# A change to a kernel

A Trainium2 kernel in raw Bass. Each change is traced through the code before it is run; then its result is given, and at the end why.

## The inputs

From the reference program:

~~~python
D_MODEL = 1024
BATCH = 1
SEQ = 256
DEPTH = 2
HEAD_DIM = 64
NSA_HEADS = 8
NSA_KV_HEADS = 2
NSA_GROUP = NSA_HEADS // NSA_KV_HEADS
NSA_WIDTH = NSA_HEADS * HEAD_DIM
KV_WIDTH = NSA_KV_HEADS * HEAD_DIM
CMP_LEN = 32
CMP_STRIDE = 16
CMP_HIDDEN = 2 * HEAD_DIM
SEL_BLOCK = 64
N_SELECT = 16
WINDOW = 512
Q_BLOCK = 128
MASK_VALUE = -1e30
SEL_FORCE = 1e6
CONV_WIDTH = 256
CONV_K = 3
HGRN_HEADS = 4
HGRN_WIDTH = HGRN_HEADS * HEAD_DIM
HGRN_CHUNK = 64
LB_FLOOR = 1e-30
MIX_WIDTH = NSA_WIDTH + CONV_WIDTH + HGRN_WIDTH
ROPE_THETA = 10000.0
MEM_LEN = 256
CROSS_HEADS = 4
CROSS_WIDTH = CROSS_HEADS * HEAD_DIM
N_GROUPS = 4
EXPERTS_PER_GROUP = 8
N_EXPERTS = N_GROUPS * EXPERTS_PER_GROUP
EXPERT_TOP_K = 2
D_EXPERT = 512
RMS_EPS = 1e-6
IN_SIZES = (NSA_WIDTH, KV_WIDTH, KV_WIDTH, KV_WIDTH, KV_WIDTH, KV_WIDTH, KV_WIDTH, NSA_HEADS * 3,
            CONV_WIDTH, CONV_WIDTH, CONV_WIDTH, HGRN_WIDTH, HGRN_WIDTH, HGRN_WIDTH, HGRN_WIDTH)
IN_WIDTH = sum(IN_SIZES)
def setup_inputs(seed: int = 0) -> dict:
    key = jax.random.key(seed)
    ks = jax.random.split(key, 24)
    f32 = jnp.float32
    def nrm(k, shape, scale):
        return jax.random.normal(k, shape, f32) * scale
    def gain(k, shape):
        return 1.0 + 0.1 * jax.random.normal(k, shape, f32)
    D = D_MODEL
    return {
        'x': nrm(ks[0], (BATCH, SEQ, D), 1.0),
        'mem': nrm(ks[1], (BATCH, MEM_LEN, D), 1.0),
        'w_in': nrm(ks[2], (DEPTH, D, IN_WIDTH), D ** -0.5),
        'conv_w': nrm(ks[3], (DEPTH, CONV_K, CONV_WIDTH), CONV_K ** -0.5),
        'cmp_pe': nrm(ks[4], (DEPTH, 2, CMP_LEN, HEAD_DIM), 0.02),
        'cmp_w1': nrm(ks[5], (DEPTH, 2, CMP_LEN * HEAD_DIM, CMP_HIDDEN), (CMP_LEN * HEAD_DIM) ** -0.5),
        'cmp_w2': nrm(ks[6], (DEPTH, 2, CMP_HIDDEN, HEAD_DIM), CMP_HIDDEN ** -0.5),
        'hgrn_lb_logits': nrm(ks[7], (DEPTH, HGRN_WIDTH), 1.0),
        'hgrn_norm': gain(ks[8], (DEPTH, HGRN_WIDTH)),
        'w_out': nrm(ks[9], (DEPTH, MIX_WIDTH, D), MIX_WIDTH ** -0.5),
        'cross_wq': nrm(ks[10], (DEPTH, D, CROSS_WIDTH), D ** -0.5),
        'cross_wkv': nrm(ks[11], (DEPTH, D, 2 * CROSS_WIDTH), D ** -0.5),
        'cross_wo': nrm(ks[12], (DEPTH, CROSS_WIDTH, D), CROSS_WIDTH ** -0.5),
        'router_group_w': nrm(ks[13], (DEPTH, D, N_GROUPS), D ** -0.5),
        'router_group_b': nrm(ks[14], (DEPTH, N_GROUPS), 0.01),
        'router_expert_w': nrm(ks[15], (DEPTH, D, N_EXPERTS), D ** -0.5),
        'router_expert_b': nrm(ks[16], (DEPTH, N_EXPERTS), 0.01),
        'expert_w_gate_up': nrm(ks[17], (DEPTH, N_EXPERTS, D, 2 * D_EXPERT), D ** -0.5),
        'expert_w_down': nrm(ks[18], (DEPTH, N_EXPERTS, D_EXPERT, D), D_EXPERT ** -0.5),
        'norm_mix': gain(ks[19], (DEPTH, D)),
        'norm_cross': gain(ks[20], (DEPTH, D)),
        'norm_mem': gain(ks[21], (DEPTH, D)),
        'norm_ffn': gain(ks[22], (DEPTH, D)),
        'norm_final': gain(ks[23], (D,)),
    }
def setup_inputs(seed=0):
    import zlib
    import numpy as np
    out = dict(_drawn_inputs(seed))
    spreads = {}
    factors = {'cmp_pe': 2.998, 'router_group_b': 4.522}
    for name, (base, spread) in spreads.items():
        noise = np.random.default_rng([zlib.crc32(name.encode()), seed]).standard_normal(out[name].shape)
        drawn = base * np.exp(spread * noise) if base else spread * noise
        out[name] = jnp.asarray(drawn.astype(out[name].dtype))
    for name, factor in factors.items():
        out[name] = (out[name] * factor).astype(out[name].dtype)
    return out
~~~

## The kernel

This version passes the check below. Parts that the changes do not touch are left out, as marked.

~~~python
from contextlib import ExitStack
import concourse.bass as bass
from concourse import mybir
F32 = mybir.dt.float32
BF16 = mybir.dt.bfloat16
U8 = mybir.dt.uint8
I32 = mybir.dt.int32
ALU = mybir.AluOpType
ACT = mybir.ActivationFunctionType
AX = mybir.AxisListType.X
P = 128
D = 1024
EPS = 1e-6
LB_FLOOR = 1e-30
# ... lines 15 to 24 left out
HALVES = [1, 2, 4, 8, 16, 32, 64]
GROUPS = [(br, tt, i, n) for tt, heads in enumerate((((0, 4),), ((0, 2), (2, 2)))) for br in ("sel", "win")
          for i, n in heads]
NN = len(GROUPS)
GROUPS += [("cross", tt, 0, 2) for tt in range(2)]
NG = len(GROUPS)
USES = {
    0: ["xT1", "dg_0", "lv1_0", "lv2_0", "lv4_0", "lv8_0", "cc", "lv16_0", "lv32_0", "ch", "lv64_0", "off_0",
# ... lines 33 to 45 stand in the diff
N_UNITS = 12
# ... lines 47 to 53 stand in the diff
def flat(ap):
    names = "abc"[:len(ap.shape) - 1]
    return ap if len(names) == 1 else ap.rearrange(f"p {' '.join(names)} -> p ({' '.join(names)})")
def hymba(nc, L, x, mem, w_units, w_gu, w_dn, norm_final,
          params, lb_logits, consts, masks, out):
    T = 256
    DEPTH = L
    E = w_gu.shape[1]
    PAIRS = E // 2
    MAXP = T // SLOTS
    NPAR = params.shape[2]
    ctx = ExitStack()
    with ctx:
        def sb(name, shape, dt=F32):
            return ctx.enter_context(nc.sbuf_tensor(name, shape, dt))
        def sem(name):
            return ctx.enter_context(nc.semaphore(name))
        banks = [ctx.enter_context(nc.psum_tensor(f"bank{b}", [P, 512], F32)) for b in range(8)]
        h = sb("h", [P, 2, 1024])
        memT = sb("memT", [P, 8, 256])
        xnT = sb("xnT", [P, 8, 256])
        xhat = sb("xhat", [P, 2, 1024])
        cst = sb("cst", [P, consts.shape[1]])
        cbf = sb("cbf", [P, 544], BF16)
        chosen_b = sb("chosen_b", [P, 2, 32], BF16)
        lvmask = sb("lvmask", [P, 8, 128], U8)
        par = sb("par", [P, DEPTH, NPAR])
        lb_in = sb("lb_in", [P, DEPTH, 2])
        lbf = sb("lbf", [P, DEPTH, 2])
        oml = sb("oml", [P, DEPTH, 2])
        small = sb("small", [P, 254])
# ... lines 85 to 89 left out
        ring = sb("ring", [P, 3, 4096])
        share = sb("share", [P, 12288])
        rest = sb("rest", [P, 4352])
        ident = cst[:, 0:128]
        perm = cst[:, 128:256]
        tri = cst[:, 256:384]
        ones = cst[:, 384:512]
# ... lines 97 to 119 left out
        def two(ap):
            return ap.rearrange("p (c t) -> p c t", c=2)
# ... lines 122 to 125 left out
        f_, q_, k_ = two(f_b), two(q_b), two(k_b)
        qt_b, kt_b = [qt0_b, qt1_b], [kt0_b, kt1_b]
        qt, kt = [two(qt0_b), two(qt1_b)], [two(kt0_b), two(kt1_b)]
        a01 = share[:, 4608:5632].rearrange("p (n h t) -> p n h t", n=4, h=2)
        A_ = [t.rearrange("p (h t) -> p h t", h=4) for t in (a0_b, a1_b, ao_b)]
        hi_ = two(hi_b)
        qraw = qraw_b.rearrange("p (i t) -> p i t", i=GRP)
        qrot = qrot_b.rearrange("p (i t) -> p i t", i=GRP)
        kraw, krot = two(kraw_b), two(krot_b)
        v_of = {"sel": two(vv[:, 0:256]), "win": two(vv[:, 256:512])}
        vblk = vblk_b.rearrange("p (i c) -> p i c", i=GRP)
        mask_in = rest[:, 0:1024].rearrange("p (m t) -> p m t", m=8)
# ... lines 138 to 143 stand in the diff
        mem_raw = two(share[:, 0:2048])
        mem_sq = two(share[:, 2048:4096])
        (cvb_b, cvc_b, cvh_b, cvy_b) = cut(rest[:, 0:2048], [512] * 4)
        cv_b, cv_c, cv_h, cv_y = two(cvb_b), two(cvc_b), two(cvh_b), two(cvy_b)
        cv_u = two(rest[:, 2048:2048 + 516])
        memk, memv, cq = [two(rest[:, 2564 + 512 * n:3076 + 512 * n]) for n in range(3)]
        coT = cv_b
        flatx = xnT[:, :, :].rearrange("p k t -> p (k t)")
        def probs(n):
            if n < NN:
                return probs_b if n % 2 else probs_a
            return flatx[:, 0:1024] if n % 2 else rest[:, 1024:2048]
        def pT_of(n):
            return pT if n < NN else flatx[:, 1024:2048]
# ... lines 158 to 161 left out
        cvw = sb("cvw", [P, 6])
        (ssq, rs, hsum, hrs, lbt, cmx, csum, crr) = cut(small[:, 0:92], [2, 2, 8, 8, 24, 16, 16, 16])
# ... lines 164 to 169 stand in the diff
        xg = xg_b.rearrange("p (k s) -> p k s", k=8)
        pm = pm_b.rearrange("p (t e s) -> p t e s", t=2, e=BLOCKS)
# ... lines 172 to 195 left out
        filled = [sem(f"bank{b}_filled") for b in range(8)]
        drained = [sem(f"bank{b}_drained") for b in range(8)]
        efilled_of = [[sem(f"ebank{b}_filled_{l}") for b in range(8)] for l in range(DEPTH)]
        edrained_of = [[sem(f"ebank{b}_drained_{l}") for b in range(8)] for l in range(DEPTH)]
        dloaded = [sem(f"dense{s}_loaded") for s in range(3)]
        eloaded_of = [[sem(f"expert{s}_loaded_{l}") for s in range(6)] for l in range(DEPTH)]
        odd_loaded_of = [[sem(f"odd_expert{s}_loaded_{l}") for s in range(3)] for l in range(DEPTH)]
        vloaded = sem("memory_value_weights_loaded")
        small_read_of = [sem(f"smaller_first_rows_read_{l}") for l in range(DEPTH)]
        half_read_of = [sem(f"gate_up_first_rows_read_{l}") for l in range(DEPTH)]
        events = {}
        def ev(name):
            of = name[0:2] if name in LEVELS_Q or name in LEVELS_K else name
            if of not in events:
                events[of] = sem(of)
            return events[of]
        def nth(name, l):
            for order in (LEVELS_Q, LEVELS_K):
                if name in order:
# ... lines 215 to 221 stand in the diff
        dve_step, pool_step, setup_step = sem("dve_step"), sem("pool_step"), sem("setup_step")
        stepped_of = [sem(f"ranks_stepped_{l}") for l in range(DEPTH)]
        onehot_of = [sem(f"onehot_ready_{l}") for l in range(DEPTH)]
        pg_of = [sem(f"gated_onehot_ready_{l}") for l in range(DEPTH)]
        class Chain:
            def __init__(self, eng, semaphore, base, steps, apart=False):
                self.apart = apart
                self.eng, self.sem, self.base, self.n, self.steps = eng, semaphore, base, 0, steps
            def link(self, ins):
                self.n += 1
                ins.then_inc(self.sem, 1)
                self.eng.wait_ge(self.sem, self.base + self.n)
                if self.apart:
                    alone(self.eng)
            def close(self):
                assert self.n == self.steps, (str(self.sem), self.n, self.steps)
        def alone(eng):
            eng.nop(nofuse=True)
        def bank_free(eng, l, use):
            b, n = PLACE[use]
            eng.wait_ge(drained[b], l * len(USES[b]) + (n + 1))
            return banks[b]
        def bank_done(ins, use):
            ins.then_inc(filled[PLACE[use][0]], 1)
        def bank_full(eng, l, use):
            b, n = PLACE[use]
            eng.wait_ge(filled[b], l * len(USES[b]) + (n + 1))
            return banks[b]
        def bank_drained(ins, use):
            ins.then_inc(drained[PLACE[use][0]], 1)
        def wait_drained(eng, l, use):
            b, n = PLACE[use]
            eng.wait_ge(drained[b], l * len(USES[b]) + (n + 2))
        def unit_view(s, n, c):
            return dense[:, s, 0:n * c].rearrange("p (k c) -> p k c", k=n)
# ... lines 257 to 269 left out
            return slot_of(s), w_dn[l, e] if part == 2 else w_gu[l, e, part]
        block = ctx.enter_context(nc.Block())
# ... lines 272 to 280 stand in the diff
                efilled, half_read, small_read = efilled_of[l], half_read_of[l], small_read_of[l]
                eloaded, odd_loaded = eloaded_of[l], odd_loaded_of[l]
                def load_unit(u):
                    s = u % 3
                    if u >= 3:
                        bank_full(sp, l, LAST_USE[u - 3])
# ... lines 287 to 354 left out
                it = sp.snap(odd_reg, min_val=1, max_val=MAXP * PAIRS)
                other_rows(PAIRS - 1, True, it)
# ... lines 357 to 363 stand in the diff
            sp.wait_ge(s_out, 16)
        @block.tensor
        def _(pe):
# ... lines 367 to 379 stand in the diff
                half_read, small_read = half_read_of[l], small_read_of[l]
                onehot_ready, pg_ready = onehot_of[l], pg_of[l]
                def wait(name):
                    pe.wait_ge(ev(name), nth(name, l))
# ... lines 384 to 386 left out
                def project_T(out_ap, lhsT_of, src, rhs_cols=slice(0, 256)):
                    for k in range(8):
                        ins = mm(out_ap, lhsT_of(k), src[:, k, rhs_cols], k == 0, k == 7)
                    return ins
# ... lines 391 to 394 left out
                def two_T(use, unit, c0, src):
                    bk = bank_free(pe, l, use)
                    for c in range(2):
                        ins = project_T(bk[:, c * 256:(c + 1) * 256],
                                        lambda k: unit[:, k, c0 + c * P:c0 + (c + 1) * P], src)
                    bank_done(ins, use)
                def two_N(use, unit, c0, c1, src):
# ... lines 402 to 405 left out
                    bank_done(ins, use)
                def turn(prefix, stage, tt, rows=xhat):
                    wait(f"xhat{tt}_{stage}" if rows is xhat else f"h{tt}_{stage}")
                    for j in range(2):
                        bk = bank_free(pe, l, f"{prefix}T{tt * 2 + j}")
                        for d in range(4):
                            k = 4 * j + d
                            ins = pe.transpose(bk[:, d * P:(d + 1) * P], rows[:, tt, k * P:(k + 1) * P], ident)
                        bank_done(ins, f"{prefix}T{tt * 2 + j}")
                if l:
                    for b in (0, 1):
# ... lines 417 to 436 stand in the diff
                    for n in range(4):
                        cols = slice((n // 2) * P, (n // 2 + 1) * P)
                        for half in range(2):
                            ch = slice(half * HD, (half + 1) * HD)
                            ins = mm(bks[half][:, n * P:(n + 1) * P], kk[ch, n % 2, cols], qq[ch, n % 2, cols],
                                     True, True)
                            if n == 3:
                                bank_done(ins, f"{name}_{half}")
# ... lines 445 to 550 left out
                def values(n):
                    wait_drained(pe, l, f"t{n}_0")
# ... lines 553 to 683 left out
                def cross_query(tt):
# ... lines 685 to 687 left out
                    for c in range(2):
                        ins = project_T(bk[:, c * P:(c + 1) * P], lambda k: wq_v[:, k, c * P:(c + 1) * P], xnT,
                                        slice(tt * P, (tt + 1) * P))
                    bank_done(ins, f"cq{tt}")
                def memory_values(tt):
                    w = wkv_v.rearrange("p (k c) -> p k c", k=8)
                    return project_N(banks[7][:, tt * 256:(tt + 1) * 256], w, 0, 256, memG_ring, tt)
                def cross_out(tt):
                    settled(f"xo{tt}")
                    for n in range(2):
                        use = f"co{2 * tt + n}"
                        bank_free(pe, l, use)
                        out_proj(use, 0, 2, 1, coT, tt, lambda k: wo_v[:, k, n * 512:(n + 1) * 512])
# ... lines 701 to 707 stand in the diff
                cross_query(0)
                bank_done(memory_values(1), "memv")
                settled("cq0")
                scores(NN)
                turn("y", "cross", 1)
                cross_query(1)
                turn_probs(NN)
                settled("cq1", "memv")
                scores(NN + 1)
                bank_free(pe, l, "xo0")
                values(NN)
# ... lines 719 to 761 left out
                def pair(t, odd, slot_of):
# ... lines 763 to 825 left out
                    for tt in range(2):
                        for n in range(2):
                            b = (6 if tt == 0 else 4) + n
                            mm(banks[b][:, 0:512], pgT[:, tt * P:(tt + 1) * P], ys[:, n * 512:(n + 1) * 512],
# ... lines 830 to 833 left out
                n_pairs = npass * PAIRS
        @block.scalar
# ... lines 836 to 849 stand in the diff
                def wait(name):
                    act.wait_ge(ev(name), nth(name, l))
                def drain(use, pairs):
                    bk = bank_full(act, l, use)
                    for out_ap, part, scale in pairs:
                        ins = copy(out_ap, part(bk), scale)
                    return ins
                def squares(stage, tt):
                    return act.activation(xhat[:, tt, :], h[:, tt, :], ACT.Square, accum_out=ssq[:, tt:tt + 1])
                def scale(stage):
                    act.activation(xhat[:, 0, :], h[:, 0, :], ACT.Identity,
                                   scale=rs[:, 0:1]).then_inc(ev("xhat0_" + stage), 1)
# ... lines 862 to 867 left out
                def turned(prefix, gain, tt):
                    bk = bank_full(act, l, f"{prefix}T{2 * tt + 1}")
                    alone(act)
                    for d in range(4):
                        ins = act.activation(xnT[:, 4 + d, tt * P:(tt + 1) * P], bk[:, d * P:(d + 1) * P],
                                             ACT.Identity, scale=pcol(l, gain + 4 + d, 1))
# ... lines 874 to 891 stand in the diff
                bank_drained(drain("ksvs", [(kraw[:, 0, :], lambda b: b[:, 0:256], 1.0),
                                            (vv[:, 0:256], lambda b: b[:, 256:512], 1.0)]), "ksvs")
                bank_drained(drain("q0", [(qraw_b[:, 0:512], whole, 1.0)]), "q0")
                bank_drained(drain("q1", [(qraw_b[:, 512:1024], whole, 1.0)]), "q1")
                bk = bank_full(act, l, "cmph")
                act.activation(cmp_e, bk[:, 0:P], ACT.Exp, scale=-1.0).then_inc(ev("cmp_e"), 1)
                bk = bank_full(act, l, "hidT")
                copy(flat(cmp_hk[:, :, :]), bk[:, 0:64])
                hid_v = bk[:, 64:128].rearrange("p (v c) -> p v c", v=KV)[:, :, 0:NCMP]
                for i in range(GRP):
                    ins = copy(cmp_hv[:, i, :].rearrange("p (v c) -> p v c", v=KV), hid_v)
                bank_drained(ins, "hidT")
                bank_drained(drain("kw", [(kraw[:, 1, :], lambda b: b[:, 0:256], 1.0)]), "kw")
# ... lines 905 to 907 left out
                bank_drained(act.activation(gate[:, :, :], b3[:, :, P:152], ACT.Exp, scale=-1.0), "vwgl")
                def exps(n):
# ... lines 910 to 912 left out
                    for v in range(2):
                        bk = banks[PLACE[f"s{n}_{v}"][0]]
                        for j in range(nh):
                            at = v * 512 + j * nk
                            s = v * nh + j
                            ins = act.activation(probs(n)[:, at:at + nk], bk[:, j * nk:(j + 1) * nk], ACT.Exp,
                                                 bias=att_nb[n % 2][:, s:s + 1], scale=HD ** -0.5,
                                                 accum_out=att_sum[n % 2][:, s:s + 1])
                        bank_drained(ins, f"s{n}_{v}")
                def keep_pT(n):
                    bank_drained(drain(f"t{n}_0", [(pT_of(n)[:, 0:512], whole, 1.0)]), f"t{n}_0")
# ... lines 924 to 927 left out
                bank_drained(drain("cb", [(cvb_b, whole, 1.0)]), "cb")
                bank_drained(drain("cmp_t", [(cmpPT, lambda b: b[:, 0:256], 1.0)]), "cmp_t")
                exps(1)
                keep_pT(0)
                bank_drained(drain("cc", [(cvc_b, whole, 1.0)]), "cc")
# ... lines 933 to 936 left out
                bank_drained(copy(hgr_b, whole(bk)), "hg")
                wait("o_tile0")
                copy(mixT[:, 0:2, 0:P], two(banks[6][:, 0:512])[:, :, 0:P]).then_inc(ev("mix0_heads01"), 1)
                exps(3)
                keep_pT(2)
                bank_drained(drain("ch", [(cvh_b, whole, 1.0)]), "ch")
                exps(4)
                keep_pT(3)
                for half in range(2):
                    use = f"off_{half}"
                    ao = A_[2].rearrange("p (c h) t -> p c h t", h=2)[:, :, half, :]
                    bank_drained(drain(use, [(ao, lambda b: two(b[:, 0:256]), 1.0)]), use)
                bank_drained(drain("hi", [(hi_b, whole, 1.0)]), "hi")
# ... lines 950 to 952 left out
                act.activation(kt0_b, whole(bk), ACT.Square).then_inc(ev("o_squares"), 1)
                keep_pT(5)
                bank_drained(drain("o6", [(mixT[:, 0:2, P:256], lambda b: two(b[:, 0:512])[:, :, P:256], 1.0)]), "o6")
                bk = bank_full(act, l, "hot")
# ... lines 957 to 959 left out
                bank_drained(ins, "hot")
                def keep_queries(tt):
                    bank_drained(drain(f"cq{tt}", [(cq[:, :, tt * P:(tt + 1) * P], lambda b: two(b[:, 0:256]), 1.0)]),
                                 f"cq{tt}")
                norm("cross", 0)
# ... lines 965 to 971 stand in the diff
                keep_pT(NN)
                exps(NN + 1)
                keep_pT(NN + 1)
                bank_drained(drain("xo1", [(coT[:, :, P:256], lambda b: two(b[:, 0:256]), 1.0)]), "xo1")
# ... lines 976 to 979 left out
                for tt in range(2):
                    wait(f"rstd{tt}_ffn")
                    act.activation(xhat[:, tt, :], h[:, tt, :], ACT.Identity,
                                   scale=rs[:, tt:tt + 1]).then_inc(ev(f"xhat{tt}_ffn"), 1)
                wait("route_in")
                act.activation(rexp[:, :, 0:5], rlog[:, :, 0:5], ACT.Exp).then_inc(ev("route_exp"), 1)
# ... lines 986 to 988 left out
                with act.Fori(0, npass * PAIRS) as t:
                    it = t
                    act.wait_ge(efilled[2], it + 1)
                    act.activation(sgate[UP, 0:512], banks[2][0:HD, 0:512], ACT.Silu).then_inc(edrained[2], 1)
                    act.wait_ge(efilled[3], it + 1)
                    act.activation(sgate[UP, 512:768], banks[3][0:HD, 0:256], ACT.Silu).then_inc(edrained[3], 1)
                    act.wait_ge(efilled[6], it * 2 + 1)
                    act.activation(ht_b, banks[6][:, 0:384], ACT.Copy).then_inc(edrained[6], 1)
                    act.wait_ge(efilled[4], it * 2 + 1)
                    act.activation(ys[0:HD, 0:512], banks[4][0:HD, 0:512], ACT.Copy).then_inc(edrained[4], 1)
                    act.wait_ge(efilled[5], it * 2 + 1)
                    for q in (0, 2):
                        ins = act.activation(ys[2 * SLOTS:3 * SLOTS, q * 256:(q + 1) * 256],
                                             banks[5][q * SLOTS:(q + 1) * SLOTS, 0:256], ACT.Copy)
                    ins.then_inc(edrained[5], 1)
                n_pairs = npass * PAIRS
            act.wait_ge(ev("h_mix"), DEPTH + 1)
            for tt in range(2):
                ins = act.activation(xhat[:, tt, :], h[:, tt, :], ACT.Square, accum_out=ssq[:, tt:tt + 1])
            ins.then_inc(ev("squares_final"), 1)
            act.wait_ge(ev("rstd_final"), 1)
            act.activation(xhat[:, 0, :], h[:, 0, :], ACT.Identity, scale=rs[:, 0:1]).then_inc(ev("xhat0_final"), 1)
        @block.gpsimd
        def _(pool):
# ... lines 1013 to 1023 stand in the diff
            for l in range(DEPTH):
                chain = Chain(pool, pool_step, l * POOL_STEPS, POOL_STEPS, apart=True)
                def wait(name):
                    pool.wait_ge(ev(name), nth(name, l))
                    alone(pool)
# ... lines 1029 to 1032 left out
                chain.link(pool.memset(cv_u[:, :, 0:2], 0.0))
                chain.link(pool.memset(g_b, 1.0))
                chain.link(pool.memset(a0_b, 0.0))
# ... lines 1036 to 1043 stand in the diff
                    return halves(g_b, L)[:, :, 0, :]
                wait("f_ready")
                tot_at = {}
# ... lines 1047 to 1055 left out
                for L in HALVES[1:] + [128]:
# ... lines 1057 to 1067 left out
                    if L == 4:
                        wait_drained(pool, l, "q0")
                        wait_drained(pool, l, "q1")
                        tt_(qrot, qraw, cos.unsqueeze(1).broadcast_to([P, GRP, 256]), ALU.mult).then_inc(ev("q_cos"), 1)
                    if L == 8:
                        wait_drained(pool, l, "ksvs")
                        wait_drained(pool, l, "kw")
                        tt_(krot, kraw, cos.unsqueeze(1).broadcast_to([P, 2, 256]), ALU.mult).then_inc(ev("k_cos"), 1)
# ... lines 1076 to 1089 left out
                tt_(flat(mixT[:, 4:6, :]), cvy_b, cvb_b, ALU.mult).then_inc(ev("conv_done"), 1)
                chain.close()
                if l + 1 < DEPTH:
                    pool.wait_ge(pg_of[l], 2)
                    alone(pool)
                    gained(xnT[:, :, :], l + 1).then_inc(ev("memG"), 1)
        @block.vector
        def _(dve):
            V = dve
            MUL, ADD, SUB, MAX, MIN, EQ, GT, LT = (ALU.mult, ALU.add, ALU.subtract, ALU.max, ALU.min, ALU.is_equal,
                                                   ALU.is_gt, ALU.is_lt)
            setup = Chain(dve, setup_step, 0, None)
            def bc(ap, *shape):
                return ap.broadcast_to([P, *shape])
            def inverse_root(link, y, squares, scale):
                n = y.shape[1]
                x, t = root_x[:, 0:n], root_t[:, 0:n]
                link(V.tensor_scalar(x, squares, scale, EPS, MUL, ADD))
                link(V.tensor_scalar(t.bitcast(I32), x.bitcast(I32), 1, None, ALU.logical_shift_right))
                link(V.tensor_scalar(y.bitcast(I32), t.bitcast(I32), -1.0, float(0x5F3759DF), MUL, ADD))
                for step in range(3):
                    link(V.tensor_tensor(t, y, y, MUL))
                    link(V.scalar_tensor_tensor(t, t, -0.5, x, MUL, MUL))
                    ins = V.scalar_tensor_tensor(y, t, 1.5, y, ADD, MUL)
# ... lines 1114 to 1154 stand in the diff
                chain = Chain(dve, dve_step, l * DVE_STEPS, DVE_STEPS)
                link = chain.link
                def wait(name):
                    dve.wait_ge(ev(name), nth(name, l))
# ... lines 1159 to 1161 left out
                def norm(stage, tt):
                    wait(f"squares{tt}_{stage}")
                    own(f"rstd{tt}_{stage}", inverse_root(link, rs[:, tt:tt + 1], ssq[:, tt:tt + 1], 1.0 / D))
# ... lines 1165 to 1167 left out
                def turned(prefix, gain, tt):
                    bk = bank_full(dve, l, f"{prefix}T{2 * tt}")
                    g = bc(pcol(l, gain, 4).unsqueeze(2), 4, P)
                    bank_drained(V.tensor_tensor(xnT[:, 0:4, tt * P:(tt + 1) * P],
                                                 bk[:, 0:512].rearrange("p (d t) -> p d t", d=4), g, MUL),
                                 f"{prefix}T{2 * tt}")
                def add_out(prefix, stage, tt):
                    for n in range(2):
                        use = f"{prefix}{tt * 2 + n}"
                        bk = bank_full(dve, l, use)
                        hh = h[:, tt, n * 512:(n + 1) * 512]
                        bank_drained(V.tensor_tensor(hh, hh, bk[:, 0:512], ADD), use)
# ... lines 1180 to 1182 left out
                def done(name, col):
                    V.memset(scratch[:, col:col + 1], 0.0).then_inc(ev(name), 1)
                done("h_mix", 25)
                wait("squares_mix")
                own("rstd_mix", inverse_root(link, rs, ssq, 1.0 / D))
# ... lines 1188 to 1193 stand in the diff
                link(V.scalar_tensor_tensor(k_b, f_b, 1e37, tmp, MIN, MUL))
                for c in range(2):
                    ins = V.tensor_scalar(f_[:, c, :], two(tmp)[:, c, :], oml[:, l, c:c + 1], lbf[:, l, c:c + 1],
                                          MUL, ADD)
                own("f_ready", ins)
# ... lines 1199 to 1204 stand in the diff
                    if L == 1:
                        wait("tot2")
                    if L < 128:
                        ff = f_b.rearrange("p (n s u) -> p n s u", s=2, u=L)
                        link(V.tensor_tensor(ff[:, :, 1, :], ff[:, :, 1, :],
                                             bc(ff[:, :, 0, L - 1:L], 256 // L, L), MUL))
                def level_mask(name, m):
                    for half in range(2):
                        use = f"{name}_{half}"
                        bk = bank_full(dve, l, use)
# ... lines 1215 to 1217 left out
                        bank_drained(V.copy_predicated(a01[:, :, half, :], bc(lvmask[:, m, :].unsqueeze(1), 4, P),
                                                       bk[:, 0:512].rearrange("p (n t) -> p n t", n=4)), use)
                prev_level = {"lv1": "dg"} | {f"lv{2 * L}": f"lv{L}" for L in HALVES[:-1]}
                def rotate(use, rot, name, last):
                    bk = bank_full(dve, l, use)
                    s = bc(sin.unsqueeze(1), 2, 256)
                    bank_drained(V.tensor_tensor(two(tmp), two(bk[:, 0:512]), s, MUL), use)
# ... lines 1225 to 1240 left out
                def normalise(n):
# ... lines 1242 to 1251 left out
                    V.tensor_tensor(pp, pp, bc(r.unsqueeze(2), 2 * nh, 512 // nh), MUL).then_inc(ev("p_scaled"), 1)
                def keep_pT(n):
                    bk = bank_full(dve, l, f"t{n}_1")
                    bank_drained(V.tensor_copy(pT_of(n)[:, 512:1024], bk[:, 0:512]), f"t{n}_1")
# ... lines 1256 to 1267 left out
                bank_drained(ins, "ckv")
# ... lines 1269 to 1275 left out
                bank_drained(V.memset(scratch[:, 26:27], 0.0), "cmph")
# ... lines 1277 to 1282 left out
                wait_drained(dve, l, "vwgl")
# ... lines 1284 to 1288 left out
                bank_drained(V.tensor_tensor(
# ... lines 1290 to 1297 left out
                for v in range(KV):
# ... lines 1299 to 1301 left out
                    bank_drained(V.tensor_tensor(cp4[:, :, v, :], sc,
# ... lines 1303 to 1321 left out
                V.tensor_tensor(cp, cp, bc(crr.unsqueeze(2), 16, NCMP), MUL).then_inc(ev("cmp_p"), 1)
# ... lines 1323 to 1334 left out
                V.tensor_copy(mixT[:, 2:4, 0:P], two(banks[7][:, 0:512])[:, :, 0:P]).then_inc(ev("mix0_heads23"), 1)
# ... lines 1336 to 1356 left out
                bank_drained(V.tensor_tensor(o_, bk[:, 0:512].rearrange("p (g e) -> p g e", e=HD),
                                             bc(hrs.unsqueeze(2), 8, HD), MUL), "av")
                wait_drained(dve, l, "av")
# ... lines 1360 to 1362 left out
                bank_drained(V.tensor_copy(mixT[:, 2:4, P:256], two(bk[:, 0:512])[:, :, P:256]), "o7")
# ... lines 1364 to 1374 left out
                bank_drained(V.tensor_copy(coT[:, :, 0:P], two(bk[:, 0:256])), "xo0")
# ... lines 1376 to 1389 left out
                bank_drained(ins, "rt")
# ... lines 1391 to 1406 left out
                V.tensor_tensor(chosen_b[:, :, :], r_o1, r_o2, ADD).then_inc(ev("chosen"), 1)
                V.tensor_tensor(rlog[:, :, 0:4], lg, bc(r_mg.unsqueeze(2), 2, 4), SUB)
                V.tensor_tensor(rlog[:, :, 4], r_e2, r_e1, SUB).then_inc(ev("route_in"), 1)
# ... lines 1410 to 1435 left out
                bank_drained(V.tensor_copy(r_cnt, bk[:, 2 * E:3 * E]), "pos")
# ... lines 1437 to 1473 left out
                with dve.Fori(0, npass * PAIRS) as t:
# ... lines 1475 to 1489 left out
                    V.tensor_copy(pgT, banks[7][0:ROWS, 0:256]).then_inc(edrained[7], 1)
                    dve.wait_ge(efilled[4], it * 2 + 1)
                    V.tensor_copy(ys[0:HD, 512:1024], banks[4][UP, 0:512]).then_inc(edrained[4], 1)
# ... lines 1493 to 1497 left out
                    for tt in range(2):
                        for n in range(2):
# ... lines 1500 to 1502 left out
                            V.tensor_tensor(hh, hh, banks[b][:, 0:512], ADD).then_inc(edrained[b], 1)
# ... lines 1504 to 1507 left out
            V.memset(scratch[:, 31:32], 0.0).then_inc(ev("h_mix"), 1)
            dve.wait_ge(s_gain, 16)
            dve.wait_ge(ev("squares_final"), 1)
            inverse_root(setup.link, rs, ssq, 1.0 / D).then_inc(ev("rstd_final"), 1)
# ... lines 1512 to 1516 left out
            V.memset(scratch[:, 32:33], 0.0).then_inc(ev("out_ready"), 1)
def constants():
# ... lines 1519 to 1542 left out
    masks = [s == t] + [(s // (2 * L) == t // (2 * L)) & (s % (2 * L) < L) & (t % (2 * L) >= L) for L in HALVES]
    return f, np.concatenate([np.stack(masks, 1).reshape(P, -1), bf], axis=1).astype(np.float32)
def kernel(**inputs):
# ... lines 1546 to 1550 left out
    L = a["w_in"].shape[0]
# ... lines 1552 to 1559 left out
    params = _np.concatenate([
# ... lines 1561 to 1584 left out
    f, masks = constants()
# ... lines 1586 to 1600 left out
~~~

## The check

Each version is built for the chip and then run in the instruction-level simulator with its race detector on. The run must end, and the outputs must be finite and agree with the reference within bounds. A version can fail by a data race, a semaphore race, a deadlock, NaN or inf, wrong values, a read of memory that it has not written, or a refusal by the build. The simulator fills memory that was never written with NaN and refuses most reads of bytes that still belong to an earlier tile.

## Change 1, to the kernel above

~~~diff
--- before.py
+++ after.py
@@ -33,13 +33,13 @@
         "wo0", "wo2", "yT0", "cq0", "yT2", "co0", "co2", "zT2"],
     1: ["xT2", "dg_1", "lv1_1", "lv2_1", "lv4_1", "cb", "lv8_1", "lv16_1", "hg", "lv32_1", "lv64_1", "off_1", "hi",
         "wo1", "wo3", "yT1", "yT3", "cq1", "co1", "co3", "zT3", "pos"],
-    2: ["memk", "xT3", "cmph", "vwgl", "cmp_s_0"] + [f"s{n}_0" for n in range(NN)] + ["av"]
+    2: ["xT3", "rsrow", "cmph", "vwgl", "cmp_s_0"] + [f"s{n}_0" for n in range(NN)] + ["av"]
        + [f"s{n}_0" for n in range(NN, NG)],
     3: ["xT0", "hf", "ksvs", "cmpo", "cmp_s_1"] + [f"s{n}_1" for n in range(NG)],
     4: ["hq", "hidT", "rk", "cmp_t"] + [f"t{n}_0" for n in range(NG)] + ["zT0"],
     5: ["ckv", "rq0"] + [f"t{n}_1" for n in range(NN)] + ["hot"] + [f"t{n}_1" for n in range(NN, NG)] + ["zT1"],
     6: ["q0", "rq1", "o6", "xo0", "rt"],
-    7: ["q1", "kw", "o7", "memv", "xo1"],
+    7: ["memk", "q1", "kw", "o7", "memv", "xo1"],
 }
 PLACE = {name: (b, n) for b, names in USES.items() for n, name in enumerate(names)}
 DVE_STEPS, POOL_STEPS = 162, 23
@@ -47,7 +47,8 @@
 W2_AT = 8 * (C_CB - C_KW)
 UNIT_COLS = [2048, 4096, 4096, 4096, 4096, W2_AT + 128, 4096, 4096, 2048, 4096, 4096, 4096]
 LAST_USE = ["memk", "hq", "ksvs", "q1", "cmph", "cmpo", "cc", "hi", "hg", "wo2", "wo3", "co3"]
-N_SETUP = 4
+N_SETUP = 2
+MEM_BANKS = [0, 4, 5, 6]
 LEVELS_Q = [f"qt{n}" for n in HALVES + [128]]
 LEVELS_K = [f"kt{n}" for n in HALVES[1:] + [128]]
 STEPS_AHEAD = 4
@@ -138,6 +139,7 @@
         (memG_b, wkv_v, probs_a, probs_b, pT, cmpPT, cmpP, xe_b, cmp_x, cmp_e, mixT_b) = cut(
             ring[:, :, :].rearrange("p s c -> p (s c)"),
             [2048, 2048, 1024, 1024, 1024, 256, 256, 1040, 128, 128, 2048])
+        mem_diag = ring[:, :, :].rearrange("p s c -> p (s c)")[:, 11024:11280]
         mixT = mixT_b.rearrange("p (k t) -> p k t", k=8)
         memG_ring = memG_b.rearrange("p (k t) -> p k t", k=8)
         xe = xe_b[:, 0:1024].rearrange("p (g a c) -> p g a c", g=4, a=16)
@@ -164,6 +166,7 @@
         att_mx, att_nb, att_sum, att_rr = [
             [small[:, 190 + 16 * n + 8 * b:198 + 16 * n + 8 * b] for b in range(2)] for n in range(4)]
         scratch = small[:, 136:172]
+        mem_rs, mem_ssq = small[:, 92:94], small[:, 94:96]
         root_x, root_t = small[:, 172:180], small[:, 180:188]
         (xg_b, ys_b, sgate, hid, ht_b, pm_b, pg_b, pgt_b) = cut(
             rest[:, :], [8 * ROWS, 1024, 768, 768, 384, 2 * ROWS, 2 * ROWS, 256])
@@ -215,7 +218,10 @@
                     return l * len(order) + order.index(name) + 1
             return l + 1
         s_consts = sem("constants_loaded")
-        s_setup = sem("inputs_loaded")
+        s_setup = sem("masks_and_bounds_loaded")
+        s_par = sem("params_loaded")
+        s_x = sem("x_loaded")
+        mem_gained = sem("mem_gained")
         s_mem = sem("mem_loaded")
         s_gain = sem("final_gain_loaded")
         s_out = sem("out_stored")
@@ -272,9 +278,11 @@
         @block.sync
         def _(sp):
             sp.dma_start(mem_raw, mem.rearrange("(t p) d -> p t d", p=P)).then_inc(s_mem, 16)
-            sp.dma_start(cst[:, :], consts).then_inc(s_consts, 16)
-            sp.dma_start(par[:, :, :], params.rearrange("l p n -> p l n")).then_inc(s_setup, 16)
-            sp.dma_start(h[:, :, :], x.rearrange("(t p) d -> p t d", p=P)).then_inc(s_setup, 16)
+            sp.dma_start(cst[:, 0:128], consts[:, 0:128]).then_inc(s_consts, 16)
+            sp.dma_start(par[:, :, :], params.rearrange("l p n -> p l n")).then_inc(s_par, 16)
+            for tt in range(2):
+                sp.dma_start(h[:, tt, :], x[tt * P:(tt + 1) * P, :]).then_inc(s_x, 16)
+            sp.dma_start(cst[:, 128:], consts[:, 128:]).then_inc(s_consts, 16)
             sp.dma_start(rest[:, 0:1568], masks).then_inc(s_setup, 16)
             sp.dma_start(lb_in[:, :, :], lb_logits).then_inc(s_setup, 16)
             for l in range(DEPTH):
@@ -357,7 +365,7 @@
                 down(PAIRS - 1, True, it)
                 sp.wait_ge(efilled[3], it + 1)
                 alone(sp)
-            sp.wait_ge(ev("memG_ring"), DEPTH)
+            sp.wait_ge(ev("memG_ring"), DEPTH - 1)
             sp.dma_start(gain_row, norm_final.partition_broadcast(P)).then_inc(s_gain, 16)
             sp.wait_ge(ev("out_ready"), 1)
             sp.dma_start(out.rearrange("(t p) d -> p t d", p=P), xhat[:, :, :]).then_inc(s_out, 16)
@@ -367,13 +375,13 @@
             def mm(out_ap, lhsT, rhs, start, stop):
                 return pe.matmul(out_ap, lhsT=lhsT, rhs=rhs, start=start, stop=stop, skip_group_check=True)
             pe.wait_ge(s_consts, 16)
-            pe.wait_ge(ev("mem_hat"), 2)
+            pe.wait_ge(s_mem, 16)
             for j in range(4):
                 for d in range(2):
                     for tt in range(2):
-                        ins = pe.transpose(banks[j][:, (d * 2 + tt) * P:(d * 2 + tt + 1) * P],
+                        ins = pe.transpose(banks[MEM_BANKS[j]][:, (d * 2 + tt) * P:(d * 2 + tt + 1) * P],
                                            mem_raw[:, tt, (2 * j + d) * P:(2 * j + d + 1) * P], ident)
-            ins.then_inc(ev("mem_turned"), 1)
+                ins.then_inc(ev("mem_turned"), 1)
             n_pairs = None
             for l in range(DEPTH):
                 efilled, edrained = efilled_of[l], edrained_of[l]
@@ -417,20 +425,36 @@
                         pe.wait_ge(edrained_of[l - 1][b], n_pairs + 2)
                     for b in (2, 3):
                         pe.wait_ge(edrained_of[l - 1][b], n_pairs * 2 + 1)
-                wait("memG")
+                    pe.wait_ge(edrained_of[l - 1][7], n_pairs * 2 + 1)
+                    pe.wait_ge(ev("memG"), l)
+                else:
+                    pe.wait_ge(mem_gained, 4)
                 unit_loaded(pe, l, 0)
-                two_T("memk", unit_view(0, 8, 256), 0, xnT)
-                turn("x", "mix", 0)
-                turn("x", "mix", 1)
+                bk = bank_free(pe, l, "memk")
+                for c in range(2):
+                    u = unit_view(0, 8, 256)
+                    ins = project_T(bk[:, c * 256:(c + 1) * 256], lambda k: u[:, k, c * P:(c + 1) * P],
+                                    xnT if l else memG_ring)
+                    if c == 1:
+                        bank_done(ins, "memk")
+                    if c == l:
+                        turn("x", "mix", 0)
+                        turn("x", "mix", 1)
                 if l:
                     for b in (4, 5):
                         pe.wait_ge(edrained_of[l - 1][b], n_pairs * 3 + 1)
-                    for b in (6, 7):
-                        pe.wait_ge(edrained_of[l - 1][b], n_pairs * 2 + 1)
+                    pe.wait_ge(edrained_of[l - 1][6], n_pairs * 2 + 1)
                 settled("xT0", "xT1", "xT2", "xT3")
                 unit_loaded(pe, l, 1)
                 u = unit_view(1, 8, 512)
                 two_T("hf", u, C_HF - C_HQ, xnT)
+                wait("mem_diag")
+                if l == 0:
+                    pe.wait_ge(s_consts, 32)
+                bk = bank_free(pe, l, "rsrow")
+                for tt in range(2):
+                    ins = mm(bk[:, tt * P:(tt + 1) * P], ones, mem_diag[:, tt * P:(tt + 1) * P], True, True)
+                bank_done(ins, "rsrow")
                 two_T("hq", u, 0, xnT)
                 def level(name, kk, qq):
                     bks = [bank_free(pe, l, f"{name}_{half}") for half in range(2)]
@@ -701,7 +725,8 @@
                 wo_v = dense[:, 2, 2048:4096].rearrange("p (k c) -> p k c", k=2)
                 turn("y", "cross", 0)
                 pe.wait_ge(vloaded, l * 16 + 16)
-                wait("memG_ring")
+                if l:
+                    pe.wait_ge(ev("memG_ring"), l)
                 bank_free(pe, l, "memv")
                 memory_values(0)
                 unit_loaded(pe, l, 11)
@@ -836,14 +861,11 @@
         def _(act):
             def copy(out_ap, in_ap, scale=1.0):
                 return act.activation(out_ap, in_ap, ACT.Copy, scale=scale)
-            act.wait_ge(s_mem, 16)
-            for tt in range(2):
-                ins = act.activation(mem_sq[:, tt, :], mem_raw[:, tt, :], ACT.Square, accum_out=ssq[:, tt:tt + 1])
-            ins.then_inc(ev("mem_squares"), 1)
-            act.wait_ge(s_consts, 16)
-            act.wait_ge(s_setup, 16 * N_SETUP)
-            act.wait_ge(ev("lb_in"), 1)
-            act.activation(flat(oml[:, :, :]), flat(lbf[:, :, :]), ACT.Exp).then_inc(ev("lb_exp"), 1)
+            def keep_mem(j):
+                act.wait_ge(mem_gained, j + 1)
+                copy(flat(memT[:, 2 * j:2 * j + 2, :]),
+                     banks[MEM_BANKS[j]][:, 0:512]).then_inc(drained[MEM_BANKS[j]], 1)
+            keep_mem(0)
             n_pairs = None
             for l in range(DEPTH):
                 efilled, edrained = efilled_of[l], edrained_of[l]
@@ -874,18 +896,33 @@
                     bank_drained(ins, f"{prefix}T{2 * tt + 1}")
                 def whole(bk):
                     return bk[:, 0:512]
+                if l == 0:
+                    act.wait_ge(s_consts, 16)
                 act.activation(scratch[:, 33:34], ident[:, 0:1], ACT.Exp)
                 if l:
                     for b in (6, 7):
                         act.wait_ge(edrained_of[l - 1][b], n_pairs * 2 + 1)
+                if l == 0:
+                    act.wait_ge(s_x, 16)
                 squares("mix", 0)
+                if l == 0:
+                    act.wait_ge(s_x, 32)
                 wait("h_mix")
                 squares("mix", 1).then_inc(ev("squares_mix"), 1)
-                bank_drained(drain("memk", [(flat(memk), whole, 1.0)]), "memk")
                 wait("rstd_mix")
                 scale("mix")
                 turned("x", G_MIX, 0)
                 turned("x", G_MIX, 1)
+                if l == 0:
+                    for j in range(1, 4):
+                        keep_mem(j)
+                    act.wait_ge(s_mem, 16)
+                    for tt in range(2):
+                        ins = act.activation(mem_sq[:, tt, :], mem_raw[:, tt, :], ACT.Square,
+                                             accum_out=mem_ssq[:, tt:tt + 1])
+                    ins.then_inc(ev("mem_squares"), 1)
+                    act.wait_ge(ev("lb_in"), 1)
+                    act.activation(flat(oml[:, :, :]), flat(lbf[:, :, :]), ACT.Exp).then_inc(ev("lb_exp"), 1)
                 bk = bank_full(act, l, "hf")
                 bank_drained(act.activation(f_b, whole(bk), ACT.Exp, scale=-1.0), "hf")
                 bank_drained(drain("hq", [(q_b, whole, HD ** -0.5)]), "hq")
@@ -965,7 +1002,10 @@
                 norm("cross", 1)
                 turned("y", G_CROSS, 0)
                 keep_queries(0)
-                bank_drained(drain("memv", [(flat(memv), whole, 1.0)]), "memv")
+                bk = bank_full(act, l, "memv")
+                for tt in range(2):
+                    ins = copy(memv[:, tt, :], bk[:, tt * 256:(tt + 1) * 256], mem_rs[:, tt:tt + 1])
+                bank_drained(ins, "memv")
                 turned("y", G_CROSS, 1)
                 exps(NN)
                 keep_queries(1)
@@ -1013,11 +1053,9 @@
             for b in range(8):
                 for l in range(DEPTH):
                     pool.memset(scratch[:, b + 12 * l:b + 12 * l + 1], 0.0).then_inc(edrained_of[l][b], 1)
-            for b in range(4, 8):
-                pool.memset(scratch[:, 4 + b:5 + b], 0.0).then_inc(drained[b], 1)
-            pool.wait_ge(s_consts, 16)
-            pool.wait_ge(s_setup, 16 * N_SETUP)
-            pool.wait_ge(ev("memT_ready"), 1)
+            for n, b in enumerate((1, 2, 3, 7)):
+                pool.memset(scratch[:, 8 + n:9 + n], 0.0).then_inc(drained[b], 1)
+            pool.wait_ge(ev("setup_done"), 1)
             def gained(place, l):
                 gain = pcol(l, G_MEM, 8).unsqueeze(2).broadcast_to([P, 8, 256])
                 return pool.tensor_tensor(place, memT[:, :, :], gain, ALU.mult)
@@ -1036,8 +1074,9 @@
                 chain.link(pool.memset(xe[:, :, :, NCMP - 1], 0.0))
                 chain.link(pool.memset(xe_b[:, 1024:1040], 0.0))
                 pool.memset(a1_b, 0.0).then_inc(ev("a_zero"), 1)
-                wait("xhat1_mix")
-                gained(memG_ring, l).then_inc(ev("memG_ring"), 1)
+                if l:
+                    wait("xhat1_mix")
+                    gained(memG_ring, l).then_inc(ev("memG_ring"), 1)
                 def halves(ap, L):
                     return ap.rearrange("p (n s u) -> p n s u", s=2, u=L)
                 def lower(L):
@@ -1114,41 +1153,35 @@
                     if step < 2:
                         link(ins)
                 return ins
-            dve.wait_ge(s_mem, 16)
-            dve.wait_ge(ev("mem_squares"), 1)
-            setup.link(inverse_root(setup.link, rs, ssq, 1.0 / D))
-            for tt in range(2):
-                V.tensor_scalar(mem_raw[:, tt, :], mem_raw[:, tt, :], rs[:, tt:tt + 1], None,
-                                MUL).then_inc(ev("mem_hat"), 1)
-            dve.wait_ge(s_consts, 16)
-            dve.wait_ge(s_setup, 16 * N_SETUP)
-            V.tensor_copy(lvmask[:, :, :], mask_in).then_inc(ev("masks"), 1)
-            V.tensor_copy(cbf[:, :], rest[:, 1024:1568]).then_inc(ev("masks"), 1)
-            mx, tot_, run = lbt[:, 0:2], lbt[:, 2:4], lbt[:, 4:6]
-            setup.link(V.tensor_reduce(mx, lb_in[:, :, :].rearrange("p l c -> p c l"), AX, MAX))
-            V.tensor_tensor(lbf[:, :, :], lb_in[:, :, :], bc(mx.unsqueeze(1), DEPTH, 2), SUB).then_inc(ev("lb_in"), 1)
-            dve.wait_ge(ev("lb_exp"), 1)
-            setup.link(V.tensor_reduce(tot_, oml[:, :, :].rearrange("p l c -> p c l"), AX, ADD))
-            setup.link(V.reciprocal(tot_, tot_))
-            setup.link(V.tensor_tensor(oml[:, :, :], oml[:, :, :], bc(tot_.unsqueeze(1), DEPTH, 2), MUL))
-            setup.link(V.tensor_copy(lbf[:, 0, :], oml[:, 0, :]))
-            for j in range(1, DEPTH):
-                setup.link(V.tensor_tensor(lbf[:, j, :], lbf[:, j - 1, :], oml[:, j, :], ADD))
-            setup.link(V.tensor_copy(run, oml[:, 0, :]))
-            setup.link(V.tensor_tensor(lbf[:, :, :], lbf[:, :, :], bc(run.unsqueeze(1), DEPTH, 2), SUB))
-            setup.link(V.tensor_scalar(oml[:, :, :], lbf[:, :, :], -1.0, 1.0, MUL, ADD))
-            setup.link(V.tensor_scalar(lbf[:, :, :], lbf[:, :, :], LB_FLOOR, None, MAX))
-            dve.wait_ge(ev("mem_turned"), 1)
+            dve.wait_ge(s_par, 16)
             for j in range(4):
+                dve.wait_ge(ev("mem_turned"), j + 1)
                 g = bc(pcol(0, G_MEM + 2 * j, 2).unsqueeze(2), 2, 256)
-                ins = V.tensor_tensor(xnT[:, 2 * j:2 * j + 2, :], two(banks[j][:, 0:512]), g, MUL)
-            ins.then_inc(ev("memG"), 1)
-            for j in range(4):
-                V.tensor_copy(flat(memT[:, 2 * j:2 * j + 2, :]), banks[j][:, 0:512]).then_inc(drained[j], 1)
-            for j in range(4):
-                dve.wait_ge(drained[j], 1)
-            dve.wait_ge(ev("masks"), 2)
-            V.memset(scratch[:, 24:25], 0.0).then_inc(ev("memT_ready"), 1)
+                V.tensor_tensor(memG_ring[:, 2 * j:2 * j + 2, :], two(banks[MEM_BANKS[j]][:, 0:512]), g,
+                                MUL).then_inc(mem_gained, 1)
+            def set_up():
+                dve.wait_ge(ev("mem_squares"), 1)
+                setup.link(inverse_root(setup.link, mem_rs, mem_ssq, 1.0 / D))
+                dve.wait_ge(s_consts, 32)
+                dve.wait_ge(s_setup, 16 * N_SETUP)
+                V.tensor_copy(lvmask[:, :, :], mask_in).then_inc(ev("masks"), 1)
+                V.tensor_copy(cbf[:, :], rest[:, 1024:1568]).then_inc(ev("masks"), 1)
+                mx, tot_, run = lbt[:, 0:2], lbt[:, 2:4], lbt[:, 4:6]
+                setup.link(V.tensor_reduce(mx, lb_in[:, :, :].rearrange("p l c -> p c l"), AX, MAX))
+                V.tensor_tensor(lbf[:, :, :], lb_in[:, :, :], bc(mx.unsqueeze(1), DEPTH, 2), SUB).then_inc(ev("lb_in"), 1)
+                dve.wait_ge(ev("lb_exp"), 1)
+                setup.link(V.tensor_reduce(tot_, oml[:, :, :].rearrange("p l c -> p c l"), AX, ADD))
+                setup.link(V.reciprocal(tot_, tot_))
+                setup.link(V.tensor_tensor(oml[:, :, :], oml[:, :, :], bc(tot_.unsqueeze(1), DEPTH, 2), MUL))
+                setup.link(V.tensor_copy(lbf[:, 0, :], oml[:, 0, :]))
+                for j in range(1, DEPTH):
+                    setup.link(V.tensor_tensor(lbf[:, j, :], lbf[:, j - 1, :], oml[:, j, :], ADD))
+                setup.link(V.tensor_copy(run, oml[:, 0, :]))
+                setup.link(V.tensor_tensor(lbf[:, :, :], lbf[:, :, :], bc(run.unsqueeze(1), DEPTH, 2), SUB))
+                setup.link(V.tensor_scalar(oml[:, :, :], lbf[:, :, :], -1.0, 1.0, MUL, ADD))
+                setup.link(V.tensor_scalar(lbf[:, :, :], lbf[:, :, :], LB_FLOOR, None, MAX))
+                dve.wait_ge(ev("masks"), 2)
+                V.memset(scratch[:, 24:25], 0.0).then_inc(ev("setup_done"), 1)
             for l in range(DEPTH):
                 efilled, edrained = efilled_of[l], edrained_of[l]
                 onehot_ready, pg_ready, stepped = onehot_of[l], pg_of[l], stepped_of[l]
@@ -1188,6 +1221,11 @@
                 V.tensor_scalar(xhat[:, 1, :], h[:, 1, :], rs[:, 1:2], None, MUL).then_inc(ev("xhat1_mix"), 1)
                 turned("x", G_MIX, 0)
                 turned("x", G_MIX, 1)
+                if l == 0:
+                    set_up()
+                for tt in range(2):
+                    ins = V.tensor_scalar(mem_diag[:, tt * P:(tt + 1) * P], ident, mem_rs[:, tt:tt + 1], None, MUL)
+                ins.then_inc(ev("mem_diag"), 1)
                 wait_drained(dve, l, "hf")
                 link(V.tensor_scalar(tmp, f_b, 1e37, 1.0, MIN, ADD))
                 link(V.reciprocal(tmp, tmp))
@@ -1199,6 +1237,11 @@
                 for c in range(2):
                     ins = V.tensor_scalar(k_[:, c, :], k_[:, c, :], oml[:, l, c:c + 1], None, MUL)
                 ins.then_inc(ev("k_ready"), 1)
+                bk = bank_full(dve, l, "rsrow")
+                bank_drained(V.tensor_copy(mem_diag, bk[:, 0:256]), "rsrow")
+                wait_drained(dve, l, "rsrow")
+                bk = bank_full(dve, l, "memk")
+                bank_drained(V.tensor_tensor(memk, two(bk[:, 0:512]), bc(mem_diag.unsqueeze(1), 2, 256), MUL), "memk")
                 def level_q(L):
                     i = (HALVES + [128]).index(L)
                     own(f"qt{L}", V.tensor_tensor(qt_b[i % 2], q_b, f_b, MUL))
~~~

### Trace

1. The diff, in order.
- `USES`: "memk" moves to bank 7 entry 0; bank 2 becomes "xT3", "rsrow". `N_SETUP` becomes 2; `MEM_BANKS = [0, 4, 5, 6]`.
- `mem_diag` = ring columns 11024:11280; `mem_rs`, `mem_ssq` = small 92:96. New semaphores `s_par`, `s_x`, `mem_gained`.
- SP: consts is split into two DMAs on `s_consts`; x is split into two DMAs on `s_x`; params gets `s_par`; the final gain waits `DEPTH - 1`.
- PE: transposes unnormalised mem with one increment per bank; memk reads `memG_ring` at l=0; turns are interleaved; rsrow matmuls are added; memory_values waits only for l>0.
- ACT: `keep_mem`, late mem squares and lb Exp, memv scaled by `mem_rs`.
- Pool: memsets for banks 1, 2, 3, 7; waits `setup_done`; `memG_ring` only for l>0.
- DVE: early gain multiply, `set_up()` after `turned`, `mem_diag`, rsrow copy, memk multiply.

2. Space of `mem_diag`. The ring cut sums to 2048+2048+1024+1024+1024+256+256+1040+128+128+2048 = 11024. Columns 11024:11280 lie behind `mixT_b` and inside 12288. Each layer rewrites it before its use, so expert weights left there by layer 0 are not read as the row.

3. Does `mem_rs` overlap something? The printed cut fills small 0:92, scratch is 136:172, roots 172:188, att 190:254. Names for 96:136 or an alias of 92:96 would be in the omitted lines; nothing printed touches 92:96.

4. Initial drained counts. Pool gives banks 1, 2, 3, 7 one each; `keep_mem` gives 0, 4, 5, 6 one each. `bank_free` of entry 0 needs 1. At l=1 memk needs `drained[7] >= 6 + 1`, with six uses in layer 0: 7. Bank 2 keeps its length, so its counts hold too. Pool writes scratch 8..11, apart from 0..7 and 12..19.

5. Could the l=0 start deadlock? PE transposes into banks 0, 4, 5, 6 need only DMAs. DVE raises `mem_gained` 1..4. ACT's `keep_mem(0)` frees bank 0, which xT1 needs. PE does memk c=0, turns, then c=1. ACT and DVE drain xT0..3. ACT then keeps banks 4, 5, 6 and raises `mem_squares`; DVE in `set_up` raises `lb_in`, ACT answers `lb_exp`, DVE raises `setup_done` and `mem_diag`. PE meanwhile passes hf and waits on `mem_diag`, which depends on no later PE work. rsrow needs `drained[2] >= 2` (memset 1, xT3 2). No cycle.

6. rsrow counts and values. `filled[2]` goes 1 (xT3), 2 (rsrow); `wait_drained` wants n+2 = 3, reached by the DVE copy. The matmul of ones with diag(rs) puts rs[t] in every partition, shape [P, 256]; the later `start` clears bits, not the first half's data. `memk` [P, 2, 256] times the row broadcast over c is the per-token scale. memv has tokens on partitions, so `mem_rs[:, tt:tt+1]` is right there. The scale commutes with the projection.

7. Does scores(NN) see DVE's memk? q1 is bank 7 entry 1 and its `bank_free` wants `drained[7] >= 2`, given by DVE's memk multiply. That closes it.

8. Layer 1. `ev("memG")` now has only Pool's increment, value 1 = l. `memG_ring` likewise is 1, matching PE's wait and SP's `DEPTH - 1` = 1. With c == l the turns follow both memk halves, so xnT is fully read before `turned` overwrites it. The bank 7 wait on `edrained` was moved before memk.

9. Removed waits at setup. `pcol` on DVE is covered by `s_par`; ACT inherits it through `mem_gained`. Share: f_b is written by ACT after its own mem squares, with the `lb_in` round trip between. Pool's memsets of g_b and a0_b follow `setup_done`, hence `mem_squares`. The masks in `rest` are read before `setup_done`, and Pool's cv_u comes after it. PE's read of `ones` has `s_consts, 32`, and `set_up` also waits 32.

10. The split loads. SP issues
`sp.dma_start(cst[:, 0:128], consts[:, 0:128]).then_inc(s_consts, 16)`, then params, two x loads, then `sp.dma_start(cst[:, 128:], consts[:, 128:]).then_inc(s_consts, 16)`, with no wait between. PE does `pe.wait_ge(s_consts, 16)` and transposes with `ident` = cst 0:128; ACT also waits 16 and reads `ident[:, 0:1]`.
Can 16 be reached without the first DMA complete? The Trainium skill's page "DMA: Bandwidth & Descriptors" says each of up to 16 engines posts its own +1, completion is not FIFO per issuing engine, and two in-flight DMAs on one semaphore can satisfy the earlier threshold early. Say engine 7 is late: the first DMA gives 15, the second's engine 0 gives 1, and the value is 16 with the ident rows of engine 7 absent. Before the change `s_consts` had a single DMA, so 16 was its full count.

11. Is any other wait closing it? `s_mem` covers mem only, and it says nothing about ident. PE's first transpose has only those two waits, so nothing orders it with all of ident's writes.

12. `s_x` has the same form: two loads back to back, `act.wait_ge(s_x, 16)` and then `squares("mix", 0)` on `h[:, 0, :]`. The 16 may mix increments from the tt=0 and tt=1 loads. The wait at 32 is complete, but the read at 16 comes first. By contrast the two DMAs on `s_setup` are awaited only at 16 * 2 = 32, the full sum, which is sound; `s_par` has one DMA.

13. Weighing. Layout, counts, scaling and bank hand-offs trace clean. The intermediate waits `s_consts >= 16` and `s_x >= 16` can each be met by different increments; they stand at the very start and are present on every schedule, as the second DMA is issued without waiting for the first. The forecast is a semaphore race, first on `s_consts` or `s_x`. The remaining doubt is whether the checker treats one queue's DMAs as finishing in order, in which case nothing printed fails.

Verdict before the run: it fails with a semaphore race (chance of passing: 30 in 100).

### Result

The version failed with a semaphore race.

~~~text
SemaphoreRace: PE (I-1682) waits for semaphore $174 constants_loaded >= 16, which can be met by SP (I-53) (incremented it to 16) and also by SP (I-57) (incremented it to 32): on hardware the wait may pass after either.
~~~

## Trying a fix

Steps 10 and 11 found this fault: PE's `pe.wait_ge(s_consts, 16)` is the reported wait on `constants_loaded`, and SP's I-53 and I-57 are the two halves of the split consts load. The repair gives the identity load its own count. Step 12's `s_x` has the same slip and is mended too.

~~~diff
--- before.py
+++ after.py
@@ -48,5 +48,5 @@
 UNIT_COLS = [2048, 4096, 4096, 4096, 4096, W2_AT + 128, 4096, 4096, 2048, 4096, 4096, 4096]
 LAST_USE = ["memk", "hq", "ksvs", "q1", "cmph", "cmpo", "cc", "hi", "hg", "wo2", "wo3", "co3"]
-N_SETUP = 2
+N_SETUP = 3
 MEM_BANKS = [0, 4, 5, 6]
 LEVELS_Q = [f"qt{n}" for n in HALVES + [128]]
@@ -221,5 +221,5 @@
         s_setup = sem("masks_and_bounds_loaded")
         s_par = sem("params_loaded")
-        s_x = sem("x_loaded")
+        s_x = [sem(f"x{tt}_loaded") for tt in range(2)]
         mem_gained = sem("mem_gained")
         s_mem = sem("mem_loaded")
@@ -282,6 +282,6 @@
             sp.dma_start(par[:, :, :], params.rearrange("l p n -> p l n")).then_inc(s_par, 16)
             for tt in range(2):
-                sp.dma_start(h[:, tt, :], x[tt * P:(tt + 1) * P, :]).then_inc(s_x, 16)
-            sp.dma_start(cst[:, 128:], consts[:, 128:]).then_inc(s_consts, 16)
+                sp.dma_start(h[:, tt, :], x[tt * P:(tt + 1) * P, :]).then_inc(s_x[tt], 16)
+            sp.dma_start(cst[:, 128:], consts[:, 128:]).then_inc(s_setup, 16)
             sp.dma_start(rest[:, 0:1568], masks).then_inc(s_setup, 16)
             sp.dma_start(lb_in[:, :, :], lb_logits).then_inc(s_setup, 16)
@@ -451,5 +451,5 @@
                 wait("mem_diag")
                 if l == 0:
-                    pe.wait_ge(s_consts, 32)
+                    pe.wait_ge(s_setup, 16 * N_SETUP)
                 bk = bank_free(pe, l, "rsrow")
                 for tt in range(2):
@@ -904,8 +904,8 @@
                         act.wait_ge(edrained_of[l - 1][b], n_pairs * 2 + 1)
                 if l == 0:
-                    act.wait_ge(s_x, 16)
+                    act.wait_ge(s_x[0], 16)
                 squares("mix", 0)
                 if l == 0:
-                    act.wait_ge(s_x, 32)
+                    act.wait_ge(s_x[1], 16)
                 wait("h_mix")
                 squares("mix", 1).then_inc(ev("squares_mix"), 1)
@@ -1163,5 +1163,5 @@
                 dve.wait_ge(ev("mem_squares"), 1)
                 setup.link(inverse_root(setup.link, mem_rs, mem_ssq, 1.0 / D))
-                dve.wait_ge(s_consts, 32)
+                dve.wait_ge(s_consts, 16)
                 dve.wait_ge(s_setup, 16 * N_SETUP)
                 V.tensor_copy(lvmask[:, :, :], mask_in).then_inc(ev("masks"), 1)
~~~

`s_consts` now counts only the identity load, each half of x has its own semaphore, and the remaining constants join `s_setup`, whose three loads are awaited only at the full 48. PE and DVE both wait for that sum before using them. One semaphore is added in all. The main risk is a second fault hidden behind the first, such as an alias of `mem_rs` or `mem_diag` or a dependency on a removed wait in left-out lines. Chance of passing: 72 in 100.

The patched version passed the check.

The run confirms that both early waits pass the race detector; the patched version was not run on a chip. The patch cures the fault: `s_consts` and each `s_x[tt]` count one load, and `s_setup` is awaited only at 48. It gives up nothing of the change: PE's new wait on `s_setup` follows `wait("mem_diag")`, which already comes after the same wait in `set_up`. No hunk was run alone.

## Why change 1 failed

The deciding rule is in the Trainium skill's page "DMA: Bandwidth & Descriptors": a load's engines finish independently, and two loads in flight on one semaphore can together fill a count meant for the first. Before the change `s_consts` had one load, and x was covered by the full sum on `s_setup`.

By that page a chip is exposed too: the transposes of mem could use stale identity rows. No chip run shows it (not run).

The trace in hindsight. The forecast was right. Step 10 decided it, and step 11 found no other wait that covers `ident`. The result settles step 13's doubt whether the checker treats one queue's DMAs as finishing in order: it does not. Step 12's second fault, two loads on `s_x` with a wait for 16, is not in the message; the patched version gives each load its own semaphore, so no run shows whether the check would have refused it. Step 3 (who else uses small 92:96), step 5 (no cycle) and step 7 (q1's `bank_free`) rested partly on left-out lines; the patched version keeps those layouts and hand-offs and passed the check.

To carry over. When a change splits one load into several on the same semaphore, check every wait below the new total: a partial count does not say which load landed, unless each later load is issued only after that wait has passed or after the loads that it counts have landed. A wait for the full sum, or one semaphore per load, does.
